# A change to a kernel

A Trainium2 kernel in Tile for eight cores. Each change is traced through the code before it is run; then its result is given, and at the end why.

## The inputs

From the reference program:

~~~python
D_MODEL = 1024
BATCH = 1
SEQ = 512
DEPTH = 2
N_A_LAYERS = DEPTH // 2
N_B_LAYERS = DEPTH - N_A_LAYERS
SSM_EXPAND = 2
SSM_D_INNER = SSM_EXPAND * D_MODEL
SSM_HEAD_DIM = 64
SSM_HEADS = SSM_D_INNER // SSM_HEAD_DIM
SSM_GROUPS = 4
SSM_HEADS_PER_GROUP = SSM_HEADS // SSM_GROUPS
SSM_STATE = 128
SSM_CONV = 4
SSM_CHUNK = 128
SSM_CONV_DIM = SSM_D_INNER + 2 * SSM_GROUPS * SSM_STATE
SSM_IN_DIM = 2 * SSM_D_INNER + 2 * SSM_GROUPS * SSM_STATE + SSM_HEADS
SB_HEADS = 16
SB_HEAD_DIM = 64
SB_WIDTH = SB_HEADS * SB_HEAD_DIM
SB_BLOCK = 128
D_FF = 2816
FFN_CONV = 3
PLE_DIM = 256
NORM_EPS = 1e-6
SSM_NORM_EPS = 1e-5
kernel_name = "yoco_mamba2_stickbreak_hybrid"
~~~

The reference program's inputs, by name, type and shape, before any split over the cores:

~~~text
x: bfloat16 [1, 512, 1024]
p: bfloat16 [2, 1, 512, 256]
attn_norm: bfloat16 [2, 1024]
ffn_norm: bfloat16 [2, 1024]
ple_norm: bfloat16 [2, 1024]
ssm_in_proj: bfloat16 [1, 1024, 5152]
ssm_conv_w: bfloat16 [1, 4, 3072]
ssm_conv_b: bfloat16 [1, 3072]
ssm_dt_bias: bfloat16 [1, 32]
ssm_a_log: bfloat16 [1, 32]
ssm_d: bfloat16 [1, 32]
ssm_norm: bfloat16 [1, 2048]
ssm_out_proj: bfloat16 [1, 2048, 1024]
kv_norm: bfloat16 [1024]
w_kv: bfloat16 [1024, 2048]
w_q: bfloat16 [1, 1024, 1024]
w_o: bfloat16 [1, 1024, 1024]
ffn_up: bfloat16 [2, 1024, 5632]
ffn_conv_w: bfloat16 [2, 3, 5632]
ffn_conv_b: bfloat16 [2, 5632]
ffn_down: bfloat16 [2, 2816, 1024]
ple_gate: bfloat16 [2, 1024, 1024]
ple_proj: bfloat16 [2, 256, 1024]
final_norm: bfloat16 [1024]
~~~

## The kernel

This version passes the check below.

~~~python
import numpy as np
import ml_dtypes
import concourse.bass as bass
from concourse import mybir
ALL8 = ("core_a", "core_b", "hbm")
G = [list(range(8))]
BF = mybir.dt.bfloat16
FH = mybir.dt.float16
F32 = mybir.dt.float32
A = mybir.ActivationFunctionType
OP = mybir.AluOpType
NCH = 2
TT = 4 // NCH
T = 128 * TT
N = 16 * TT
FW = 1026
def input_shard_spec():
    return {
        "ssm_dt_bias": (None, ALL8),
        "ssm_a_log": (None, ALL8),
        "ssm_d": (None, ALL8),
        "ssm_norm": (None, ALL8),
        "ssm_out_proj": (None, ALL8, None),
        "w_q": (None, None, ALL8),
        "w_o": (None, ALL8, None),
        "ffn_down": (None, ALL8, None),
    }
def _consts():
    i = np.arange(128)
    p, f = i[:, None], i[None, :]
    cols = {
        "ident": (p == f),
        "tri_le": (p <= f),
        "tri_gt": (p > f),
        "mask": np.where(p <= f, -1e30, 0.0),
        "pair": (p % 16 == f % 16) & (p // 32 == f // 32),
        "sel": (p % 16 == np.arange(16)[None, :]),
    }
    off, parts, o = {}, [], 0
    for k, v in cols.items():
        v = np.asarray(v, dtype=np.float32)
        off[k] = (o, v.shape[1])
        o += v.shape[1]
        parts.append(v)
    return off, np.concatenate(parts, axis=1).astype(ml_dtypes.bfloat16)
def kernel(tc, ins, outs):
    nc = tc.nc
    off, table = _consts()
    ctab = nc.inline_tensor(table, name="consts")
    pidv = nc.sync.partition_id()
    pid = nc.sync.snap(pidv)
    grp = nc.sync.snap(pidv // 2)
    out = outs[0]
    with tc.sbuf_pool(name="w", bufs=1) as W, tc.sbuf_pool(name="s", bufs=2) as S, tc.psum_pool(name="ps", bufs=8) as PS:
        def ps(shape, dt=F32):
            return PS.tile(shape, dt, name="ps", tag="ps")
        def wt(name, shape, dt=BF, tag=None):
            return W.tile(shape, dt, name=name, tag=tag or name)
        ld = nc.sync.dma_start
        qa = nc.scalar.dma_start
        qp = nc.gpsimd.dma_start
        xt = wt("xt", [128, 4, 1024])
        cst = wt("cst", [128, table.shape[1]])
        for t in range(4):
            qa(out=xt[:, t, :], in_=ins["x"][0, t * 128:(t + 1) * 128, :])
            if t == 1:
                qa(out=cst[:], in_=ctab[:, :])
        uni = wt("uni", [128, 2, 128])
        nc.gpsimd.memset(uni[:, 0], 1.0)
        nc.gpsimd.memset(uni[:, 1], 1.0 / 1024)
        def C(k):
            if k in ("ones", "mean"):
                return uni[:, 0 if k == "ones" else 1]
            o, w = off[k]
            return cst[:, o:o + w]
        prm = wt("prm", [66, 128])
        for nm, r in (("attn_norm", 0), ("ffn_norm", 16), ("ple_norm", 32)):
            qa(out=prm[r:r + 16, :], in_=ins[nm].rearrange("l (k p) -> (l k) p", p=128))
        for nm, r in (("kv_norm", 48), ("final_norm", 56)):
            qa(out=prm[r:r + 8, :], in_=ins[nm].rearrange("(k p) -> k p", p=128))
        qa(out=prm[64:66, :], in_=ins["ssm_norm"][0].rearrange("(i p) -> i p", p=128))
        hv = wt("hv", [128, 16])
        qp(out=hv[:, 0:4], in_=ins["ssm_dt_bias"][0:1, :].to_broadcast([128, 4]))
        qp(out=hv[:, 4:8], in_=ins["ssm_a_log"][0:1, :].to_broadcast([128, 4]))
        dsk = ins["ssm_d"][0].rearrange("(i h) -> h i", h=2)
        for h in range(2):
            qp(out=hv[h * 64:(h + 1) * 64, 8:10], in_=dsk[h:h + 1, :].to_broadcast([64, 2]))
        w_in = wt("w_in", [128, 8, 768])
        w_dt = wt("w_dt", [128, 8, 4])
        ipj = ins["ssm_in_proj"][0].rearrange("(k p) c -> p k c", p=128)
        ld(out=w_dt[:], in_=ipj[:, :, bass.ds(pid * 4 + 5120, 4)])
        ld(out=w_in[:, :, 256:384], in_=ipj[:, :, bass.ds(grp * 128 + 4096, 128)])
        ld(out=w_in[:, :, 384:512], in_=ipj[:, :, bass.ds(grp * 128 + 4608, 128)])
        ld(out=w_in[:, :, 0:256], in_=ipj[:, :, bass.ds(pid * 256 + 2048, 256)])
        cwr = wt("cwr", [5, 512])
        for r0, r1, src in ((0, 4, ins["ssm_conv_w"][0]), (4, 5, ins["ssm_conv_b"])):
            ld(out=cwr[r0:r1, 0:256], in_=src[:, bass.ds(pid * 256, 256)])
            ld(out=cwr[r0:r1, 256:512].rearrange("k (b n) -> k b n", b=2),
               in_=src[:, 2048:3072].rearrange("k (b m) -> k b m", b=2)[:, :, bass.ds(grp * 128, 128)])
        ld(out=w_in[:, :, 512:768], in_=ipj[:, :, bass.ds(pid * 256, 256)])
        w_out = wt("w_out", [128, 2, 1024])
        ld(out=w_out[:], in_=ins["ssm_out_proj"][0].rearrange("(i p) c -> p i c", p=128))
        xo, po = [], []
        for c in range(NCH):
            x_ = wt(f"xo{c}", [N, 1024], tag=f"xo{c}")
            ld(out=x_[:], in_=ins["x"][0, c * T:(c + 1) * T, :].rearrange("(t m) f -> t m f", m=128)[:, bass.ds(pid * 16, 16), :])
            xo.append(x_)
        fw = wt("fw", [8, 2, 352])
        ld(out=fw[0:6], in_=ins["ffn_conv_w"].rearrange("l k (g c) -> (l k) g c", g=2)[:, :, bass.ds(pid * 352, 352)])
        ld(out=fw[6:8], in_=ins["ffn_conv_b"].rearrange("l (g c) -> l g c", g=2)[:, :, bass.ds(pid * 352, 352)])
        w_up, w_dn, w_pg, w_pp = [], [], [], []
        def load_ffn(l):
            u = wt(f"w_up{l}", [128, 8, 704], tag=("w_up0", "w_in")[l])
            src = ins["ffn_up"][l].rearrange("(k p) c -> p k c", p=128)
            for k in range(0, 8, 4):
                for g in range(2):
                    ld(out=u[:, k:k + 4, g * 352:(g + 1) * 352], in_=src[:, k:k + 4, bass.ds(pid * 352 + g * 2816, 352)])
            w_up.append(u)
            d = wt(f"w_dn{l}", [128, 3, 1024], tag=("w_dn0", "w_qkv")[l])
            for j in range(3):
                n = 128 if j < 2 else 96
                ld(out=d[0:n, j, :], in_=ins["ffn_down"][l, j * 128:j * 128 + n, :])
            w_dn.append(d)
            g = wt(f"w_pg{l}", [128, 8, 1024], tag="w_pg")
            src = ins["ple_gate"][l].rearrange("(k p) c -> p k c", p=128)
            for k in range(0, 8, 2):
                ld(out=g[:, k:k + 2, :], in_=src[:, k:k + 2, :])
            w_pg.append(g)
            pp = wt(f"w_pp{l}", [128, 2, 1024])
            ld(out=pp[:], in_=ins["ple_proj"][l].rearrange("(k p) c -> p k c", p=128))
            w_pp.append(pp)
        load_ffn(0)
        for c in range(NCH):
            p_ = wt(f"po{c}", [N, 2, 256])
            for l in range(2):
                ld(out=p_[:, l, :], in_=ins["p"][l, 0, c * T:(c + 1) * T, :].rearrange("(t m) f -> t m f", m=128)[:, bass.ds(pid * 16, 16), :])
            po.append(p_)
        w_qkv = wt("w_qkv", [128, 8, 384])
        kvs = ins["w_kv"].rearrange("(k p) c -> p k c", p=128)
        ld(out=w_qkv[:, :, 0:128], in_=ins["w_q"][0].rearrange("(k p) c -> p k c", p=128))
        ld(out=w_qkv[:, :, 128:256], in_=kvs[:, :, bass.ds(pid * 128, 128)])
        ld(out=w_qkv[:, :, 256:384], in_=kvs[:, :, bass.ds(pid * 128 + 1024, 128)])
        wqh = wt("wqh", [128, 8, 384], FH, tag="xt")
        w_o = wt("w_o", [128, 1024])
        ld(out=w_o[:], in_=ins["w_o"][0])
        load_ffn(1)
        idh = wt("idh", [128, 128], FH)
        nc.gpsimd.tensor_copy(idh[:], C("ident"))
        prmT = wt("prmT", [128, 66], F32)
        pg64 = wt("pg64", [128, 24], F32)
        cwT = wt("cwT", [128, 4, 5], F32)
        hvf = wt("hvf", [128, 16], F32)
        aneg = wt("aneg", [128, 4], F32)
        fwT = wt("fwT", [128, 2, 3, 8], F32)
        dgc = wt("dgc", [128, 4, 4, 128], tag="dg1")
        dgD = wt("dgD", [128, 2, 128])
        w_outh = wt("w_outh", [128, 2, 1024], FH)
        dgf = []
        def params_a():
            pt = ps([128, 66], BF)
            nc.tensor.transpose(pt[:], prm[:], C("ident")[0:66, 0:66])
            nc.vector.tensor_copy(prmT[:], pt[:])
        def params_h():
            nc.vector.tensor_copy(hvf[:, 0:10], hv[:, 0:10])
            nc.scalar.activation(aneg[:], hvf[:, 4:8], A.Exp)
            nc.vector.tensor_scalar(aneg[:], aneg[:], -1.0, None, OP.mult)
        def params_b():
            pt = ps([128, 4, 5])
            for j in range(4):
                nc.tensor.matmul(pt[:, j, :], cwr[:, j * 128:(j + 1) * 128], C("ident")[0:5, 0:5], start=True, stop=True)
            nc.vector.tensor_copy(cwT[:], pt[:])
            for j in (2, 3, 0, 1):
                nc.gpsimd.tensor_tensor(dgc[:, j], C("ident").unsqueeze(1).to_broadcast([128, 4, 128]), cwT[:, j, 0:4].unsqueeze(2).to_broadcast([128, 4, 128]), OP.mult)
            nc.gpsimd.tensor_tensor(dgD[:], C("ident").unsqueeze(1).to_broadcast([128, 2, 128]), hvf[:, 8:10].unsqueeze(2).to_broadcast([128, 2, 128]), OP.mult)
            nc.gpsimd.tensor_scalar(pg64[:, 0:16], prmT[:, 32:48], 1.0 / 64, None, OP.mult)
            nc.gpsimd.tensor_scalar(pg64[:, 16:24], prmT[:, 56:64], 1.0 / 64, None, OP.mult)
        def out_params():
            for i in range(2):
                nc.gpsimd.tensor_scalar(w_outh[:, i, :], w_out[:, i, :], prmT[:, 64 + i:65 + i], None, OP.mult)
        def ffn_params():
            pt = ps([128, 2, 3, 8])
            for gv in range(2):
                for j in range(3):
                    n = 128 if j < 2 else 96
                    nc.tensor.matmul(pt[0:n, gv, j, :], fw[:, gv, j * 128:j * 128 + n], C("ident")[0:8, 0:8], start=True, stop=True)
            for p0, p1, j0, j1 in ((0, 128, 0, 2), (0, 96, 2, 3)):
                nc.vector.tensor_copy(fwT[p0:p1, :, j0:j1], pt[p0:p1, :, j0:j1])
        def ffn_diag(l):
            d = wt(f"dgf{l}", [128, 6, 3, 128], tag=f"dg{l}")
            for gv in range(2):
                for j in range(3):
                    n = 128 if j < 2 else 96
                    nc.gpsimd.tensor_tensor(d[0:n, gv * 3 + j], C("ident")[0:n].unsqueeze(1).to_broadcast([n, 3, 128]),
                                            fwT[0:n, gv, j, l * 3:l * 3 + 3].unsqueeze(2).to_broadcast([n, 3, 128]), OP.mult)
            dgf.append(d)
        def qkv_params():
            for k in range(8):
                nc.gpsimd.tensor_scalar(wqh[:, k, 0:128], w_qkv[:, k, 0:128], prmT[:, 8 + k:9 + k], 0.125, OP.mult, OP.mult)
                nc.gpsimd.tensor_scalar(wqh[:, k, 128:384], w_qkv[:, k, 128:384], prmT[:, 48 + k:49 + k], None, OP.mult)
        def gain(r):
            return prmT[:, r:r + 8]
        I32 = mybir.dt.int32
        def rsqrt(x, shape, out_=None):
            g = S.tile(shape, F32, name="rq_g")
            e = S.tile(shape, F32, name="rq_e")
            y = out_ if out_ is not None else S.tile(shape, F32, name="rq_y")
            nc.vector.tensor_scalar(g[:].bitcast(I32), x[:].bitcast(I32), -0.5, 1594952294.0, OP.mult, OP.add)
            nc.vector.tensor_tensor(e[:], g[:], g[:], OP.mult)
            nc.vector.tensor_tensor(e[:], e[:], x[:], OP.mult)
            nc.vector.scalar_tensor_tensor(e[:], in0=e[:], scalar=-2.25332035, in1=e[:], op0=OP.add, op1=OP.mult)
            nc.vector.scalar_tensor_tensor(y[:], in0=e[:], scalar=2.28252904, in1=g[:], op0=OP.add, op1=OP.mult)
            return y
        marks = {}
        def st(lat, need=(), **eng):
            return lat, need, eng
        def run(flows):
            free = {}
            live = []
            for f in flows:
                try:
                    live.append([f, 0.0, next(f)])
                except StopIteration:
                    pass
            while live:
                best = None
                for i, (f, ready, (lat, need, eng)) in enumerate(live):
                    if any(n not in marks for n in need):
                        continue
                    t0 = max([ready] + [marks[n] for n in need] + [free.get(e, 0.0) for e in eng])
                    if best is None or t0 < best[0] - 1e-9:
                        best = (t0, i)
                assert best is not None, [x[2] for x in live]
                t0, i = best
                f, _, (lat, need, eng) = live[i]
                for e, b in eng.items():
                    free[e] = t0 + b
                run.now = t0 + max([lat] + list(eng.values()))
                live[i][1] = run.now
                try:
                    live[i][2] = next(f)
                except StopIteration:
                    live.pop(i)
        def mark(k):
            marks[k] = run.now
        hx = [wt(f"hx{c}", [128, 8, T], FH, tag=f"agr_k{c}") for c in range(NCH)]
        def stage0(c):
            yield st(1.1, act=1.1 * (TT + 1) // 2, dve=1.1 * TT // 2)
            ss = S.tile([128, TT], F32, name="ss")
            for t in range(TT):
                xs = xt[:, c * TT + t, :]
                junk = W.tile([128, 1024], BF, name="junk", tag=f"dec{2 + t % 2}")
                if (c * TT + t) % 2 == 0:
                    nc.scalar.activation(junk[:], xs, A.Square, accum_out=ss[:, t:t + 1])
                else:
                    nc.vector.scalar_tensor_tensor(junk[:], in0=xs, scalar=1.0, in1=xs, op0=OP.mult, op1=OP.mult, accum_out=ss[:, t:t + 1])
            if c == 0:
                params_a()
            yield st(1.4 + 0.2 * TT, dve=1.0)
            nc.vector.tensor_scalar(ss[:], ss[:], 1.0 / 1024, 1e-6, OP.mult, OP.add)
            rs = rsqrt(ss, [128, TT])
            dg = S.tile([128, TT, 128], FH, name="dgx", tag="cd")
            for t in range(TT):
                nc.vector.tensor_scalar(dg[:, t, :], C("ident"), rs[:, t:t + 1], None, OP.mult)
            for t in range(TT):
                yield st(1.2, pe=0.6, act=0.7, dve=0.6)
                for hf in range(2):
                    pt = ps([128, 4, 128])
                    for k in range(4):
                        nc.tensor.matmul(pt[:, k, :], xt[:, c * TT + t, (hf * 4 + k) * 128:(hf * 4 + k + 1) * 128], dg[:, t, :], start=True, stop=True)
                    if hf == 0:
                        nc.vector.tensor_tensor(hx[c][:, 0:4, t * 128:(t + 1) * 128], pt[:], gain(0)[:, 0:4].unsqueeze(2).to_broadcast([128, 4, 128]), OP.mult)
                    else:
                        for k in range(4):
                            nc.scalar.mul(hx[c][:, 4 + k, t * 128:(t + 1) * 128], pt[:, k, :], gain(4)[:, k:k + 1])
        ux = [wt(f"ux{c}", [128, 4, 3 + T], FH, tag=f"uf{c}") for c in range(NCH)]
        xsl = [wt(f"xsl{c}", [128, 4, T], FH, tag=f"agr_f{c}") for c in range(NCH)]
        zs = [wt(f"zs{c}", [128, 2, T], FH, tag=f"rcv_d{c}") for c in range(NCH)]
        dtt = [wt(f"dtt{c}", [128, TT, 4], F32) for c in range(NCH)]
        ahl = [wt(f"ahl{c}", [128, 2, TT, 4]) for c in range(NCH)]
        eD, eA = {}, {}
        def decay(c):
            yield st(0.5, pe=0.3, dve=0.3)
            if c == 0:
                params_h()
            pd = ps([128, TT, 4])
            for t in range(TT):
                for k in range(8):
                    nc.tensor.matmul(pd[:, t, :], hx[c][:, k, t * 128:(t + 1) * 128], w_dt[:, k, :], start=(k == 0), stop=(k == 7))
            sh = [128, TT, 4]
            v, e, q, y, r = (S.tile(sh, F32, name=f"sp_{n}") for n in "veqyr")
            nc.vector.tensor_tensor(v[:], pd[:], hvf[:, 0:4].unsqueeze(1).to_broadcast(sh), OP.add)
            nc.vector.scalar_tensor_tensor(e[:], in0=v[:], scalar=-1.0, in1=v[:], op0=OP.mult, op1=OP.min)
            nc.scalar.activation(e[:], e[:], A.Exp)
            yield st(2.2, dve=1.2)
            nc.vector.tensor_scalar(q[:], e[:], -0.07330983, 0.25271385, OP.mult, OP.add)
            nc.vector.tensor_tensor(q[:], q[:], e[:], OP.mult)
            nc.vector.scalar_tensor_tensor(q[:], in0=q[:], scalar=-0.48601312, in1=e[:], op0=OP.add, op1=OP.mult)
            nc.vector.scalar_tensor_tensor(y[:], in0=q[:], scalar=0.99958982, in1=e[:], op0=OP.add, op1=OP.mult)
            nc.scalar.activation(r[:], y[:], A.Exp, scale=-1.0)
            nc.vector.scalar_tensor_tensor(r[:], in0=e[:], scalar=1.0, in1=r[:], op0=OP.add, op1=OP.mult)
            nc.vector.scalar_tensor_tensor(y[:], in0=y[:], scalar=-1.0, in1=r[:], op0=OP.add, op1=OP.add)
            nc.vector.scalar_tensor_tensor(dtt[c][:], in0=v[:], scalar=0.0, in1=y[:], op0=OP.max, op1=OP.add)
            ad = S.tile(sh, F32, name="ad")
            nc.vector.tensor_tensor(ad[:], dtt[c][:], aneg[:].unsqueeze(1).to_broadcast(sh), OP.mult)
            nc.vector.tensor_copy(ahl[c][:, 0], ad[:])
            nc.vector.tensor_tensor(ahl[c][:, 1], ad[:], ahl[c][:, 0], OP.subtract)
            for t in range(TT):
                yield st(0.8, dve=0.7)
                rhs = S.tile([128, 2, 4, 128], BF, name="rhs")
                for i in range(2):
                    nc.vector.tensor_tensor(rhs[:, i], C("tri_le").unsqueeze(1).to_broadcast([128, 4, 128]),
                                            ahl[c][:, i, t, :].unsqueeze(2).to_broadcast([128, 4, 128]), OP.mult)
                yield st(1.6, pe=1.0, act=1.0)
                both = wt(f"dec{c * TT + t}", [128, 2, 4, 128], FH)
                for nm, dd, mat, d in (("eD", eD, "tri_gt", both[:, 0]), ("eA", eA, "ones", both[:, 1])):
                    if nm == "eA" and c == 0 and t == 0:
                        continue
                    p = ps([128, 4, 128])
                    for i in range(2):
                        nc.tensor.matmul(p[:], C(mat), rhs[:, i], start=(i == 0), stop=(i == 1))
                    nc.scalar.activation(d, p[:], A.Exp)
                    dd[c, t] = d
            mark(f"dec{c}")
        PM = 0.53 * T / 1000
        def in_proj(c):
            alldec = [f"dec{i}" for i in range(NCH)]
            for j in (2, 3, 0, 1):
                yield st(8 * PM + 0.4, pe=8 * PM, dve=0.3, need=[f"hx{c}"] + ([f"ux{c - 1}"] if c else []))
                u = ux[c][:, j, :]
                if c == 0:
                    nc.gpsimd.memset(u[:, 0:3], 0.0)
                else:
                    nc.scalar.copy(u[:, 0:3], ux[c - 1][:, j, T:T + 3])
                p = ps([128, T])
                for k in range(8):
                    nc.tensor.matmul(p[:], w_in[:, k, j * 128:(j + 1) * 128], hx[c][:, k, :], start=(k == 0), stop=(k == 7))
                nc.vector.tensor_copy(u[:, 3:], p[:])
            mark(f"ux{c}")
            for j in (2, 3, 0, 1):
                yield st(0.5, pe=4 * PM, act=0.3, need=alldec + ["cw"])
                p = ps([128, T])
                for k in range(4):
                    nc.tensor.matmul(p[:], dgc[:, j, k, :], ux[c][:, j, k:k + T], start=(k == 0), stop=(k == 3))
                nc.scalar.activation(xsl[c][:, j, :], p[:], A.Silu, bias=cwT[:, j, 4:5])
            for j in range(2):
                yield st(8 * PM + 0.4, pe=8 * PM, act=0.3)
                p = ps([128, T])
                for k in range(8):
                    nc.tensor.matmul(p[:], w_in[:, k, 512 + j * 128:512 + (j + 1) * 128], hx[c][:, k, :], start=(k == 0), stop=(k == 7))
                nc.scalar.activation(zs[c][:, j, :], p[:], A.Silu)
        state = wt("state", [128, 4, 64], F32)
        stateb = wt("stateb", [128, 4, 64], FH)
        snd1 = [wt(f"snd1{c}", [128, TT, FW], FH, tag=f"snd{c}") for c in range(NCH)]
        rcv1 = [wt(f"rcv1{c}", [128, TT, FW], FH, tag=f"rcv_o{c}") for c in range(NCH)]
        def ssd(c, t):
            first, last = (c == 0 and t == 0), (c == NCH - 1 and t == TT - 1)
            it = c * TT + t
            sl = slice(t * 128, (t + 1) * 128)
            Bt, Ct = xsl[c][:, 2, sl], xsl[c][:, 3, sl]
            yield st(1.3, pe=0.3, dve=0.9, act=0.2, pool=1.1)
            if not first:
                cd = S.tile([128, 4, 128], FH, name="cd")
                nc.vector.tensor_tensor(cd[:], eA[c, t], Ct.unsqueeze(1).to_broadcast([128, 4, 128]), OP.mult)
            pC = ps([128, 128])
            nc.tensor.matmul(pC[:], Bt, Ct, start=True, stop=True)
            pt = ps([128, 384], FH)
            for j in (0, 1, 2):
                nc.tensor.transpose(pt[:, j * 128:(j + 1) * 128], xsl[c][:, j, sl], idh[:])
            cbm = S.tile([128, 128], FH, name="cbm")
            nc.vector.tensor_tensor(cbm[:], pC[:], C("tri_le"), OP.mult)
            xr = S.tile([128, 4, 64], FH, name="xr")
            nc.vector.tensor_tensor(xr[:], pt[:, 0:256].rearrange("p (h d) -> p h d", h=4), dtt[c][:, t, :].unsqueeze(2).to_broadcast([128, 4, 64]), OP.mult)
            M = S.tile([128, 4, 128], FH, name="M")
            nc.vector.tensor_tensor(M[:], eD[c, t], cbm[:].unsqueeze(1).to_broadcast([128, 4, 128]), OP.mult)
            if not last:
                bt = S.tile([128, 128], FH, name="bt", tag="xr2")
                nc.scalar.copy(bt[:], pt[:, 256:384])
                yield st(0.9, pe=0.15, dve=0.8, act=0.2, need=[f"ssd{it - 1}"] if it else [])
                xrd = S.tile([128, 4, 64], FH, name="xrd", tag="hn")
                nc.vector.tensor_tensor(xrd[:], xr[:], eD[c, t][:, :, 127:128].to_broadcast([128, 4, 64]), OP.mult)
                pS = ps([128, 4, 64])
                nc.tensor.matmul(pS[:], bt[:], xrd[:], start=True, stop=True)
            yield st(0.6, pe=0.6, dve=0.4, need=[f"ssd{it - 1}"] if it else [])
            py = ps([128, 2, 128])
            for i in range(2):
                nc.tensor.matmul(py[:, i, :], dgD[:, i, :], xsl[c][:, i, sl], start=True, stop=False)
                for h in (2 * i, 2 * i + 1):
                    o = py[(h % 2) * 64:(h % 2) * 64 + 64, i, :]
                    nc.tensor.matmul(o, xr[:, h, :], M[:, h, :], start=False, stop=first)
                    if not first:
                        nc.tensor.matmul(o, stateb[:, h, :], cd[:, h, :], start=False, stop=True)
            g = S.tile([128, 2, 128], FH, name="g")
            nc.vector.tensor_tensor(g[:], py[:], zs[c][:, :, sl], OP.mult)
            if not last:
                if first:
                    nc.vector.tensor_copy(state[:], pS[:])
                else:
                    nc.vector.tensor_tensor(state[:], state[:], eA[c, t][:, :, 127:128].to_broadcast([128, 4, 64]), OP.mult)
                    nc.vector.tensor_tensor(state[:], state[:], pS[:], OP.add)
                nc.vector.tensor_copy(stateb[:], state[:])
            mark(f"ssd{it}")
            yield st(1.5, pe=1.1, dve=1.0, act=0.8)
            g2 = S.tile([128, 2, 128], BF, name="g2")
            nc.scalar.activation(g2[:], g[:], A.Square)
            for hf in range(2):
                p = ps([128, 512])
                for i in range(2):
                    nc.tensor.matmul(p[:], g[:, i, :], w_outh[:, i, hf * 512:(hf + 1) * 512], start=(i == 0), stop=(i == 1))
                if hf == 0:
                    nc.scalar.copy(snd1[c][:, t, 0:512], p[:])
                else:
                    nc.vector.tensor_copy(snd1[c][:, t, 512:1024], p[:])
            pq = ps([128, 2])
            for i in range(2):
                nc.tensor.matmul(pq[:, 0:1], g2[:, i, :], C("ones")[:, 0:1], start=(i == 0), stop=(i == 1))
            s2 = snd1[c][:, t, 1024:1026].bitcast(BF)
            nc.vector.tensor_copy(s2[:, 0:1], pq[:, 0:1])
            nc.vector.tensor_tensor(s2[:, 1:2], pq[:, 0:1], s2[:, 0:1], OP.subtract)
        XT = 2.6 + 0.003 * T
        def a2a(c, snd, rcv):
            with tc.collective(replica_groups=G, shared_outs=[rcv[:]], sems=1, stream=f"c{c}") as cc:
                inc = cc.remote_dma_broadcast_einops(rcv[:].rearrange("p t f -> p (t f)"), snd[:].rearrange("p t f -> p (t f)"),
                                                     remote_sem=cc.sems[0], rearrange="R (S a) f -> S (R a) f")
                cc.wait_inc(cc.sems[0], inc, acquire=[rcv[:]])
        def gather(c, snd, rcv):
            with tc.collective(replica_groups=G, shared_outs=[rcv], sems=1, stream=f"c{c}") as cc:
                inc = cc.remote_dma_broadcast_einops(rcv, snd, remote_sem=cc.sems[0], repeat="R p f -> S p R f")
                cc.wait_inc(cc.sems[0], inc, acquire=[rcv])
        h = [wt(f"h{c}", [128, 8, N], F32) for c in range(NCH)]
        def fold(c, rcv, sel, residual):
            hp = ps([128, 8, N])
            for k in range(8):
                if residual == "x":
                    nc.tensor.matmul(hp[:, k, :], xo[c][:, k * 128:(k + 1) * 128], C("ident")[0:N, 0:N], start=True, stop=False)
                for t in range(TT):
                    nc.tensor.matmul(hp[:, k, t * 16:(t + 1) * 16], rcv[:, t, k * 128:(k + 1) * 128], sel[:, t, :] if sel is not None else C("sel"),
                                     start=(residual != "x"), stop=(residual != "x" or t == TT - 1))
            if residual == "x":
                nc.vector.tensor_copy(h[c][:], hp[:])
            else:
                nc.vector.tensor_tensor(h[c][:], h[c][:], hp[:], OP.add)
        def fold1(c):
            yield st(2.2, pe=0.1, dve=1.3)
            pr = ps([128, TT])
            for i in range(2):
                nc.tensor.matmul(pr[:], C("pair"), rcv1[c][:, :, 1024 + i:1025 + i].bitcast(BF)[:, :, 0], start=(i == 0), stop=(i == 1))
            rs = S.tile([128, TT], F32, name="rs1")
            nc.vector.tensor_scalar(rs[:], pr[:], 1.0 / 512, 1e-5, OP.mult, OP.add)
            rs = rsqrt(rs, [128, TT])
            sel = S.tile([128, TT, 16], FH, name="selr")
            for t in range(TT):
                nc.vector.tensor_scalar(sel[:, t, :], C("sel"), rs[:, t:t + 1], None, OP.mult)
            yield st(1.0, pe=0.4, dve=0.3)
            fold(c, rcv1[c], sel, "x")
        def sumsq(c):
            sq = S.tile([128, 8, N], BF, name="sq")
            nc.scalar.activation(sq[:], h[c][:], A.Square)
            return sq
        def rowscale(c, sq, scale=1.0):
            pr = ps([128, N])
            for k in range(8):
                nc.tensor.matmul(pr[:], C("mean"), sq[:, k, :], start=(k == 0), stop=(k == 7))
            rs = S.tile([128, N], F32, name="rs")
            nc.vector.tensor_scalar(rs[:], pr[:], scale ** -2, 1e-6 * scale ** -2, OP.mult, OP.add)
            return rsqrt(rs, [128, N])
        agb = {}
        def norm_gather(c, nm, grow):
            snd = wt(f"ags_{nm}{c}", [128, 8, N], FH)
            rcv = wt(f"agr_{nm}{c}", [128, 8, 8, N], FH, tag=f"agr_{nm[0]}{c}")
            yield st(2.8, pe=0.15, act=0.3, dve=1.5)
            sq = sumsq(c)
            src = h[c]
            if grow is not None:
                src = S.tile([128, 8, N], F32, name="hg")
                nc.gpsimd.tensor_tensor(src[:], h[c][:], gain(grow).unsqueeze(2).to_broadcast([128, 8, N]), OP.mult)
            rs = rowscale(c, sq)
            nc.vector.tensor_tensor(snd[:], src[:], rs[:].unsqueeze(1).to_broadcast([128, 8, N]), OP.mult)
            gather(c, snd[:].rearrange("p k n -> p (k n)"), rcv[:].rearrange("p r k n -> p r (k n)"))
            agb[nm, c] = rcv
            yield st(XT)
        def mov(nm, c, k):
            return agb[nm, c][:, :, k, :].rearrange("p r (t a) -> p t r a", t=TT)
        uf = [[wt(f"uf{l}{c}", [128, 6, 2 + T], FH, tag=f"uf{c}") for c in range(NCH)] for l in range(2)]
        act = [[wt(f"act{l}{c}", [128, 3, T], FH, tag=f"act{c}") for c in range(NCH)] for l in range(2)]
        def ffn(l, c, nm):
            def up(j, gv):
                n = 128 if j < 2 else 96
                u = uf[l][c][0:n, gv * 3 + j, :]
                if c == 0:
                    nc.gpsimd.memset(u[:, 0:2], 0.0)
                else:
                    nc.scalar.copy(u[:, 0:2], uf[l][c - 1][0:n, gv * 3 + j, T:T + 2])
                p = ps([128, T])
                for k in range(8):
                    nc.tensor.matmul(p[0:n, :].rearrange("p (t r a) -> p t r a", t=TT, r=8), w_up[l][:, k, gv * 352 + j * 128:gv * 352 + j * 128 + n], mov(nm, c, k), start=(k == 0), stop=(k == 7))
                if gv == 0:
                    nc.scalar.copy(u[:, 2:], p[0:n, :])
                else:
                    nc.vector.tensor_copy(u[:, 2:], p[0:n, :])
            def conv(j, gv):
                n = 128 if j < 2 else 96
                p = ps([128, T])
                for k in range(3):
                    nc.tensor.matmul(p[0:n, :], dgf[l][0:n, gv * 3 + j, k, 0:n], uf[l][c][0:n, gv * 3 + j, k:k + T], start=(k == 0), stop=(k == 2))
                return p
            def glu(j):
                n = 128 if j < 2 else 96
                pg = conv(j, 0)
                pv = conv(j, 1)
                sg = S.tile([128, T], FH, name="sg")
                nc.scalar.activation(sg[0:n], pg[0:n, :], A.Silu, bias=fwT[0:n, 0, j, 6 + l:7 + l])
                nc.vector.scalar_tensor_tensor(act[l][c][0:n, j, :], in0=pv[0:n, :], scalar=fwT[0:n, 1, j, 6 + l:7 + l], in1=sg[0:n], op0=OP.add, op1=OP.mult)
            for j in range(3):
                for gv in range(2):
                    yield st(8 * PM, pe=8 * PM, act=0.3 * (1 - gv), dve=0.3 * gv, need=[f"uf{l}{c - 1}"] if c else [])
                    up(j, gv)
                if j == 2:
                    mark(f"uf{l}{c}")
                if j:
                    yield st(6 * PM, pe=6 * PM, act=0.3, dve=0.4)
                    glu(j - 1)
            yield st(6 * PM + 0.7, pe=6 * PM, act=0.3, dve=0.4)
            glu(2)
        def proj_send(c, nm, parts):
            snd = wt(f"snd_{nm}{c}", [128, TT, 1024], FH, tag=f"snd{c}")
            rcv = wt(f"rcv_{nm}{c}", [128, TT, 1024], FH, tag=f"rcv_{nm[:2]}{c}")
            for t in range(TT):
                yield st(len(parts) * 0.52 + 0.3, pe=len(parts) * 0.52, act=0.5, dve=0.6)
                for hf in range(2):
                    p = ps([128, 512])
                    for i, (lhs, rhs) in enumerate(parts):
                        nc.tensor.matmul(p[:], lhs(t), rhs(hf), start=(i == 0), stop=(i == len(parts) - 1))
                    if hf == 0:
                        nc.scalar.copy(snd[:, t, 0:512], p[:])
                    else:
                        nc.vector.tensor_copy(snd[:, t, 512:1024], p[:])
            a2a(c, snd, rcv)
            yield st(XT + 0.6)
            return rcv
        def ffn_down(l, c):
            parts = []
            for j in range(3):
                n = 128 if j < 2 else 96
                parts.append((lambda t, j=j, n=n: act[l][c][0:n, j, t * 128:(t + 1) * 128],
                              lambda hf, j=j, n=n: w_dn[l][0:n, j, hf * 512:(hf + 1) * 512]))
            return (yield from proj_send(c, f"dn{l}", parts))
        pj = {}
        def ple_proj(l, c):
            yield st(1.5, pe=0.5, act=0.5)
            pt = ps([128, 2, N], BF)
            for k in range(2):
                nc.tensor.transpose(pt[:, k, :], po[c][:, l, k * 128:(k + 1) * 128], C("ident")[0:N, 0:N])
            pT = S.tile([128, 2, N], FH, name="pT")
            nc.scalar.copy(pT[:], pt[:])
            pp = ps([128, 8, N])
            for j in range(8):
                for k in range(2):
                    nc.tensor.matmul(pp[:, j, :], w_pp[l][:, k, j * 128:(j + 1) * 128], pT[:, k, :], start=(k == 0), stop=(k == 1))
            r = wt(f"pj{l}{c}", [128, 8, N], FH)
            nc.scalar.mul(r[:], pp[:], 0.5)
            pj[l, c] = r
        def ple(l, c, rcv):
            yield st(1.6, pe=0.3, act=0.3, dve=0.7)
            fold(c, rcv, None, "h")
            hn = S.tile([128, 8, N], FH, name="hn", tag="hn")
            nc.vector.tensor_tensor(hn[:], h[c][:], pg64[:, 8 * l:8 * l + 8].unsqueeze(2).to_broadcast([128, 8, N]), OP.mult)
            sq = sumsq(c)
            hp = S.tile([128, 8, N], F32, name="hp")
            nc.gpsimd.tensor_tensor(hp[:], h[c][:], pj[l, c][:], OP.add)
            yield st(2.2, pe=64 * 0.06 * N / 64 + 0.3, dve=1.2)
            rs = rowscale(c, sq, 64.0)
            pg = ps([128, 8, N])
            for j in range(8):
                for k in range(8):
                    nc.tensor.matmul(pg[:, j, :], w_pg[l][:, k, j * 128:(j + 1) * 128], hn[:, k, :], start=(k == 0), stop=(k == 7))
            yield st(1.7, dve=0.8, act=0.3)
            tg = S.tile([128, 8, N], F32, name="tg", tag="hg")
            nc.vector.tensor_tensor(tg[:], pg[:], rs[:].unsqueeze(1).to_broadcast([128, 8, N]), OP.mult)
            th = S.tile([128, 8, N], FH, name="thp")
            nc.scalar.activation(th[:], tg[:], A.Tanh, scale=0.5)
            nc.vector.tensor_tensor(th[:], th[:], pj[l, c][:], OP.mult)
            nc.vector.tensor_tensor(h[c][:], hp[:], th[:], OP.add)
        qT = [wt(f"qT{c}", [128, T], FH) for c in range(NCH)]
        kT = wt("kT", [128, 512], FH)
        vv = wt("vv", [128, 4, 128], FH)
        oT = [wt(f"oT{c}", [128, T], FH) for c in range(NCH)]
        def qkv(c):
            vT = S.tile([128, T], FH, name="vT", tag="sg")
            for j, dst in ((0, qT[c][:]), (1, kT[:, c * T:(c + 1) * T]), (2, vT[:])):
                yield st(8 * PM, pe=8 * PM, act=0.3)
                p = ps([128, T])
                for k in range(8):
                    nc.tensor.matmul(p[:].rearrange("p (t r a) -> p t r a", t=TT, r=8), wqh[:, k, j * 128:(j + 1) * 128], mov("kv", c, k), start=(k == 0), stop=(k == 7))
                nc.scalar.copy(dst, p[:])
            yield st(0.8, pe=0.1 * TT, dve=0.3)
            pv = ps([128, TT, 128], FH)
            for t in range(TT):
                nc.tensor.transpose(pv[:, t, :], vT[:, t * 128:(t + 1) * 128], idh[:])
            nc.vector.tensor_copy(vv[:, c * TT:(c + 1) * TT, :], pv[:])
            mark(f"kv{c}")
        def attn(c):
            units = [(t, q_) for t in range(TT) for q_ in range(2)]
            LL = {t: (c * TT + t + 1) * 128 for t in range(TT)}
            wvs = {}
            for u in units:
                t, q_ = u
                L, hs = LL[t], slice(q_ * 64, q_ * 64 + 64)
                yield st(1.0 if u != units[-1] else 2.5, pe=0.3, act=2 * L * 0.001 + 0.2, dve=L * 0.0034 + 0.2, need=[f"kv{c - 1}"] if c else [])
                pz = ps([128, 512])
                nc.tensor.matmul(pz[:, 0:L], qT[c][hs, t * 128:(t + 1) * 128], kT[hs, 0:L], start=True, stop=False)
                nc.tensor.matmul(pz[:, L - 128:L], C("ident"), C("mask"), start=False, stop=True)
                kp = W.tile([128, 512], F32, name="kp", tag=f"dec{units.index(u) % 2}")
                nc.scalar.activation(kp[:, 0:L], pz[:, 0:L], A.Tanh, scale=0.5)
                nc.scalar.activation(kp[:, 0:L], kp[:, 0:L], A.Copy, bias=0.5, scale=-0.5)
                P = W.tile([128, 513], F32, name="P", tag=f"dec{2 + units.index(u) % 2}")
                nc.gpsimd.memset(P[:, L:L + 1], 1.0)
                nc.vector.tensor_tensor_scan(P[:, 0:L][:, ::-1], kp[:, 0:L][:, ::-1], kp[:, 0:L][:, ::-1], 1.0, OP.mult, OP.bypass)
                wv = W.tile([128, 512], FH, name="wv", tag=f"wv{units.index(u) % 4}")
                nc.vector.tensor_tensor(wv[:, 0:L], P[:, 1:L + 1], P[:, 0:L], OP.subtract)
                wvs[u] = wv
            po_ = ps([128, T])
            for u in units:
                t, q_ = u
                nb, hs = LL[t] // 128, slice(q_ * 64, q_ * 64 + 64)
                yield st(0.8 if u != units[-1] else 1.6, pe=0.14 * nb, act=0.5)
                pw = ps([128, 4, 128], FH)
                for b in range(nb):
                    nc.tensor.transpose(pw[:, b, :], wvs[u][:, b * 128:(b + 1) * 128], idh[:])
                wT = S.tile([128, 4, 128], FH, name="wT")
                nc.scalar.copy(wT[:, 0:nb], pw[:, 0:nb])
                for b in range(nb):
                    nc.tensor.matmul(po_[hs, t * 128:(t + 1) * 128], vv[:, b, hs], wT[:, b, :], start=(b == 0), stop=(b == nb - 1))
            nc.vector.tensor_copy(oT[c][:], po_[:])
            return (yield from proj_send(c, "o", [(lambda t: oT[c][:, t * 128:(t + 1) * 128], lambda hf: w_o[:, hf * 512:(hf + 1) * 512])]))
        def final(c):
            yield st(1.5, pe=0.4, dve=0.4, act=0.3)
            hn = S.tile([128, 8, N], FH, name="hn", tag="hn")
            nc.vector.tensor_tensor(hn[:], h[c][:], pg64[:, 16:24].unsqueeze(2).to_broadcast([128, 8, N]), OP.mult)
            sq = sumsq(c)
            pr = ps([N, 1])
            for k in range(8):
                nc.tensor.matmul(pr[:], sq[:, k, :], C("mean")[:, 0:1], start=(k == 0), stop=(k == 7))
            pt = ps([N, 1024], FH)
            for k in range(8):
                nc.tensor.transpose(pt[:, k * 128:(k + 1) * 128], hn[:, k, :], idh[:])
            yield st(2.2, act=0.6, dve=1.8)
            rs = S.tile([N, 1], F32, name="rsf")
            nc.vector.tensor_scalar(rs[:], pr[:], 1.0 / 4096, 1e-6 / 4096, OP.mult, OP.add)
            rs = rsqrt(rs, [N, 1])
            snd = wt(f"fs{c}", [N, 1024], BF, tag=f"xo{c}")
            rcv = wt(f"fr{c}", [N, 8, 1024], tag=("w_up0", "w_in", "xt", "w_pg")[c])
            nc.scalar.mul(snd[:, 0:512], pt[:, 0:512], rs[:, 0:1])
            nc.vector.tensor_scalar(snd[:, 512:1024], pt[:, 512:1024], rs[:, 0:1], None, OP.mult)
            gather(c, snd[:], rcv[:])
            for t in range(TT):
                tt = c * TT + t
                nc.sync.dma_start(out=out[0, tt * 128:(tt + 1) * 128, :].rearrange("(r a) f -> a r f", r=8), in_=rcv[t * 16:(t + 1) * 16])
        def chunk(c):
            yield from in_proj(c)
            for t in range(TT):
                yield from ssd(c, t)
            a2a(c, snd1[c], rcv1[c])
            yield from ple_proj(0, c)
            yield st(XT - 1.5)
            yield from fold1(c)
            yield from norm_gather(c, "f0", 16)
            yield from ffn(0, c, "f0")
            r = yield from ffn_down(0, c)
            yield from ple(0, c, r)
            yield from norm_gather(c, "kv", None)
            yield from qkv(c)
            r = yield from attn(c)
            yield st(0.6, pe=0.3, dve=0.3)
            fold(c, r, None, "h")
            yield from norm_gather(c, "f1", 24)
            yield from ffn(1, c, "f1")
            r = yield from ffn_down(1, c)
            yield from ple(1, c, r)
            yield from final(c)
        def pre(c):
            yield from stage0(c)
            mark(f"hx{c}")
            yield from decay(c)
        def prep():
            yield st(0.5, pe=0.2, dve=0.3, need=[f"hx{NCH - 1}"])
            params_b()
            mark("cw")
            yield st(2.0, need=[f"dec{NCH - 1}"])
            out_params()
            yield st(6.0)
            yield st(0.5, pe=0.2, dve=0.2)
            ffn_params()
            ffn_diag(0)
            yield st(1.0, need=[f"ssd{NCH * TT - 1}"])
            ffn_diag(1)
            yield st(1.0, need=["uf00"])
            qkv_params()
            yield st(1.0, need=["uf00"])
            for c in range(NCH):
                yield from ple_proj(1, c)
        run.now = 0.0
        with tc.manual_schedule(engines={mybir.EngineType.PE, mybir.EngineType.Activation, mybir.EngineType.DVE}):
            run([pre(c) for c in range(NCH)] + [chunk(c) for c in range(NCH)] + [prep()])
~~~

## The check

Each version is built for the chip and then run in the instruction-level simulator with its race detector on. The run must end, and the outputs must be finite and agree with the reference within bounds. A version can fail by a data race, a semaphore race, a deadlock, NaN or inf, wrong values, a read of memory that it has not written, or a refusal by the build. The simulator fills memory that was never written with NaN and refuses most reads of bytes that still belong to an earlier tile. Tile gives a tile its slot at its first write; tiles of one tag take their slots in the order in which the code first writes them, while other ready work may be reordered; a deadlock over slots is found when the kernel is built. The race detector takes semaphore waits and drains, with what follows from them, as order. Queue order serves between TensorE's matmuls and transposes, except in the row-tile case below; on another engine it does not order a compute instruction's write after an earlier compute instruction's read, whatever the distance. It also counts as data races, when nothing orders them, two engines on one PSUM bank and 32-partition quadrant, reads included; two matmuls from different row tiles of one tiling mode into one bank and quadrant; and two Pool instructions in which different Q7 cores both read or both write the same 16 partitions, the cores being counted from each operand's start partition. A wait on an engine's compute instruction covers its earlier compute instructions. Most reads of SBUF or PSUM bytes last written under another tensor's name are refused, padding included.

## Change 1, to the kernel above

~~~diff
--- before.py
+++ after.py
@@ -61,9 +61,9 @@
         qp = nc.gpsimd.dma_start
         xt = wt("xt", [128, 4, 1024])
         cst = wt("cst", [128, table.shape[1]])
-        for t in range(4):
-            qa(out=xt[:, t, :], in_=ins["x"][0, t * 128:(t + 1) * 128, :])
-            if t == 1:
+        for t0, t1 in ((0, 1), (1, 2), (2, 4)):
+            qa(out=xt[:, t0:t1, :], in_=ins["x"][0, t0 * 128:t1 * 128, :].rearrange("(t p) f -> p t f", p=128))
+            if t1 == 2:
                 qa(out=cst[:], in_=ctab[:, :])
         uni = wt("uni", [128, 2, 128])
         nc.gpsimd.memset(uni[:, 0], 1.0)
@@ -74,17 +74,23 @@
             o, w = off[k]
             return cst[:, o:o + w]
         prm = wt("prm", [66, 128])
-        for nm, r in (("attn_norm", 0), ("ffn_norm", 16), ("ple_norm", 32)):
-            qa(out=prm[r:r + 16, :], in_=ins[nm].rearrange("l (k p) -> (l k) p", p=128))
-        for nm, r in (("kv_norm", 48), ("final_norm", 56)):
-            qa(out=prm[r:r + 8, :], in_=ins[nm].rearrange("(k p) -> k p", p=128))
-        qa(out=prm[64:66, :], in_=ins["ssm_norm"][0].rearrange("(i p) -> i p", p=128))
         hv = wt("hv", [128, 16])
+        cwr = wt("cwr", [5, 512])
+        qp(out=prm[0:16, :], in_=ins["attn_norm"].rearrange("l (k p) -> (l k) p", p=128))
         qp(out=hv[:, 0:4], in_=ins["ssm_dt_bias"][0:1, :].to_broadcast([128, 4]))
         qp(out=hv[:, 4:8], in_=ins["ssm_a_log"][0:1, :].to_broadcast([128, 4]))
-        dsk = ins["ssm_d"][0].rearrange("(i h) -> h i", h=2)
-        for h in range(2):
-            qp(out=hv[h * 64:(h + 1) * 64, 8:10], in_=dsk[h:h + 1, :].to_broadcast([64, 2]))
+        ppid = nc.gpsimd.partition_id()
+        pid_p, grp_p = nc.gpsimd.snap(ppid), nc.gpsimd.snap(ppid // 2)
+        for r0, r1, src in ((0, 4, ins["ssm_conv_w"][0]), (4, 5, ins["ssm_conv_b"])):
+            qp(out=cwr[r0:r1, 0:256], in_=src[:, bass.ds(pid_p * 256, 256)])
+            qp(out=cwr[r0:r1, 256:512].rearrange("k (b n) -> k b n", b=2),
+               in_=src[:, 2048:3072].rearrange("k (b m) -> k b m", b=2)[:, :, bass.ds(grp_p * 128, 128)])
+        qp(out=hv[:, 8:12], in_=ins["ssm_d"][0:1, :].to_broadcast([128, 4]))
+        for nm, r in (("ffn_norm", 16), ("ple_norm", 32)):
+            qp(out=prm[r:r + 16, :], in_=ins[nm].rearrange("l (k p) -> (l k) p", p=128))
+        for nm, r in (("kv_norm", 48), ("final_norm", 56)):
+            qp(out=prm[r:r + 8, :], in_=ins[nm].rearrange("(k p) -> k p", p=128))
+        qp(out=prm[64:66, :], in_=ins["ssm_norm"][0].rearrange("(i p) -> i p", p=128))
         w_in = wt("w_in", [128, 8, 768])
         w_dt = wt("w_dt", [128, 8, 4])
         ipj = ins["ssm_in_proj"][0].rearrange("(k p) c -> p k c", p=128)
@@ -92,11 +98,6 @@
         ld(out=w_in[:, :, 256:384], in_=ipj[:, :, bass.ds(grp * 128 + 4096, 128)])
         ld(out=w_in[:, :, 384:512], in_=ipj[:, :, bass.ds(grp * 128 + 4608, 128)])
         ld(out=w_in[:, :, 0:256], in_=ipj[:, :, bass.ds(pid * 256 + 2048, 256)])
-        cwr = wt("cwr", [5, 512])
-        for r0, r1, src in ((0, 4, ins["ssm_conv_w"][0]), (4, 5, ins["ssm_conv_b"])):
-            ld(out=cwr[r0:r1, 0:256], in_=src[:, bass.ds(pid * 256, 256)])
-            ld(out=cwr[r0:r1, 256:512].rearrange("k (b n) -> k b n", b=2),
-               in_=src[:, 2048:3072].rearrange("k (b m) -> k b m", b=2)[:, :, bass.ds(grp * 128, 128)])
         ld(out=w_in[:, :, 512:768], in_=ipj[:, :, bass.ds(pid * 256, 256)])
         w_out = wt("w_out", [128, 2, 1024])
         ld(out=w_out[:], in_=ins["ssm_out_proj"][0].rearrange("(i p) c -> p i c", p=128))
@@ -156,12 +157,12 @@
         dgD = wt("dgD", [128, 2, 128])
         w_outh = wt("w_outh", [128, 2, 1024], FH)
         dgf = []
-        def params_a():
-            pt = ps([128, 66], BF)
-            nc.tensor.transpose(pt[:], prm[:], C("ident")[0:66, 0:66])
-            nc.vector.tensor_copy(prmT[:], pt[:])
+        def params_a(n, skip=0):
+            pt = ps([128, n], BF)
+            nc.tensor.transpose(pt[:], prm[0:n, :], C("ident")[0:n, 0:n])
+            nc.vector.tensor_copy(prmT[:, skip:n], pt[:, skip:n])
         def params_h():
-            nc.vector.tensor_copy(hvf[:, 0:10], hv[:, 0:10])
+            nc.vector.tensor_copy(hvf[:, 0:8], hv[:, 0:8])
             nc.scalar.activation(aneg[:], hvf[:, 4:8], A.Exp)
             nc.vector.tensor_scalar(aneg[:], aneg[:], -1.0, None, OP.mult)
         def params_b():
@@ -171,12 +172,15 @@
             nc.vector.tensor_copy(cwT[:], pt[:])
             for j in (2, 3, 0, 1):
                 nc.gpsimd.tensor_tensor(dgc[:, j], C("ident").unsqueeze(1).to_broadcast([128, 4, 128]), cwT[:, j, 0:4].unsqueeze(2).to_broadcast([128, 4, 128]), OP.mult)
+            for h in range(2):
+                nc.gpsimd.tensor_copy(hvf[h * 64:(h + 1) * 64, 8:10], hv[h * 64:(h + 1) * 64, 8:12].rearrange("p (i h) -> p h i", h=2)[:, h, :])
             nc.gpsimd.tensor_tensor(dgD[:], C("ident").unsqueeze(1).to_broadcast([128, 2, 128]), hvf[:, 8:10].unsqueeze(2).to_broadcast([128, 2, 128]), OP.mult)
+        def out_params():
+            params_a(66, 16)
             nc.gpsimd.tensor_scalar(pg64[:, 0:16], prmT[:, 32:48], 1.0 / 64, None, OP.mult)
             nc.gpsimd.tensor_scalar(pg64[:, 16:24], prmT[:, 56:64], 1.0 / 64, None, OP.mult)
-        def out_params():
             for i in range(2):
-                nc.gpsimd.tensor_scalar(w_outh[:, i, :], w_out[:, i, :], prmT[:, 64 + i:65 + i], None, OP.mult)
+                nc.scalar.mul(w_outh[:, i, :], w_out[:, i, :], prmT[:, 64 + i:65 + i])
         def ffn_params():
             pt = ps([128, 2, 3, 8])
             for gv in range(2):
@@ -254,7 +258,7 @@
                 else:
                     nc.vector.scalar_tensor_tensor(junk[:], in0=xs, scalar=1.0, in1=xs, op0=OP.mult, op1=OP.mult, accum_out=ss[:, t:t + 1])
             if c == 0:
-                params_a()
+                params_a(16)
             yield st(1.4 + 0.2 * TT, dve=1.0)
             nc.vector.tensor_scalar(ss[:], ss[:], 1.0 / 1024, 1e-6, OP.mult, OP.add)
             rs = rsqrt(ss, [128, TT])
@@ -399,7 +403,7 @@
                     nc.vector.tensor_tensor(state[:], state[:], pS[:], OP.add)
                 nc.vector.tensor_copy(stateb[:], state[:])
             mark(f"ssd{it}")
-            yield st(1.5, pe=1.1, dve=1.0, act=0.8)
+            yield st(1.5, pe=1.1, dve=1.0, act=0.8, need=["wo"])
             g2 = S.tile([128, 2, 128], BF, name="g2")
             nc.scalar.activation(g2[:], g[:], A.Square)
             for hf in range(2):
@@ -512,7 +516,7 @@
                 nc.vector.scalar_tensor_tensor(act[l][c][0:n, j, :], in0=pv[0:n, :], scalar=fwT[0:n, 1, j, 6 + l:7 + l], in1=sg[0:n], op0=OP.add, op1=OP.mult)
             for j in range(3):
                 for gv in range(2):
-                    yield st(8 * PM, pe=8 * PM, act=0.3 * (1 - gv), dve=0.3 * gv, need=[f"uf{l}{c - 1}"] if c else [])
+                    yield st(8 * PM, pe=8 * PM, act=0.3 * (1 - gv), dve=0.3 * gv, need=[f"dg{l}"] + ([f"uf{l}{c - 1}"] if c else []))
                     up(j, gv)
                 if j == 2:
                     mark(f"uf{l}{c}")
@@ -559,8 +563,9 @@
             r = wt(f"pj{l}{c}", [128, 8, N], FH)
             nc.scalar.mul(r[:], pp[:], 0.5)
             pj[l, c] = r
+            mark(f"pj{l}{c}")
         def ple(l, c, rcv):
-            yield st(1.6, pe=0.3, act=0.3, dve=0.7)
+            yield st(1.6, pe=0.3, act=0.3, dve=0.7, need=[f"pj{l}{c}"])
             fold(c, rcv, None, "h")
             hn = S.tile([128, 8, N], FH, name="hn", tag="hn")
             nc.vector.tensor_tensor(hn[:], h[c][:], pg64[:, 8 * l:8 * l + 8].unsqueeze(2).to_broadcast([128, 8, N]), OP.mult)
@@ -587,7 +592,7 @@
         def qkv(c):
             vT = S.tile([128, T], FH, name="vT", tag="sg")
             for j, dst in ((0, qT[c][:]), (1, kT[:, c * T:(c + 1) * T]), (2, vT[:])):
-                yield st(8 * PM, pe=8 * PM, act=0.3)
+                yield st(8 * PM, pe=8 * PM, act=0.3, need=["wqh"])
                 p = ps([128, T])
                 for k in range(8):
                     nc.tensor.matmul(p[:].rearrange("p (t r a) -> p t r a", t=TT, r=8), wqh[:, k, j * 128:(j + 1) * 128], mov("kv", c, k), start=(k == 0), stop=(k == 7))
@@ -682,19 +687,23 @@
             mark(f"hx{c}")
             yield from decay(c)
         def prep():
-            yield st(0.5, pe=0.2, dve=0.3, need=[f"hx{NCH - 1}"])
+            yield st(0.5, pe=0.2, dve=0.3, need=["hx0"])
             params_b()
             mark("cw")
-            yield st(2.0, need=[f"dec{NCH - 1}"])
+            yield st(3.0, pe=0.1, act=2.0, dve=0.2, need=["ux0"])
             out_params()
-            yield st(6.0)
+            mark("wo")
+            yield st(3.0)
             yield st(0.5, pe=0.2, dve=0.2)
             ffn_params()
             ffn_diag(0)
+            mark("dg0")
             yield st(1.0, need=[f"ssd{NCH * TT - 1}"])
             ffn_diag(1)
+            mark("dg1")
             yield st(1.0, need=["uf00"])
             qkv_params()
+            mark("wqh")
             yield st(1.0, need=["uf00"])
             for c in range(NCH):
                 yield from ple_proj(1, c)
~~~

### Trace

1. The diff, in order.
- x loads: four DMAs on the ScalarE queue become three, the last filling `xt[:, 2:4, :]`; `cst` still follows the second.
- `prm`, `hv` and `cwr` now load on the Pool queue, with the core id snapped there; `ssm_d` lands raw in `hv[:, 8:12]`.
- `params_a(n, skip)` transposes 16 rows first and all 66 later.
- `params_h` copies columns 0:8 only. Two Pool copies, on partitions 0:64 and 64:128, fill `hvf[:, 8:10]`.
- `pg64` moves to `out_params`. `w_outh` moves from Pool to ScalarE.
- New marks `wo`, `dg0`, `dg1`, `wqh`, `pj..` come with needs. `prep` starts at `hx0`, then waits for `ux0`.

2. x load. `"(t p) f -> p t f"` on rows 256 to 511 gives [128, 2, 1024], the shape of `xt[:, 2:4, :]`. Row 256 + 128t + p goes to partition p, slot 2 + t, as before. Closed by shape.

3. Pool loads. Are the registers on the right engine? `pid_p` and `grp_p` come from `nc.gpsimd.partition_id()` and are used only in `qp` calls. `cwr[0:4, 0:256]` has columns pid*256, and the two blocks at 2048 and 2560 plus grp*128 fill 256:512. All five rows and 512 columns are written. dtypes match, so no cast arises, and Pool-issued DMAs may carry irregular patterns. `cwr` is a single-tag tile whose declaration only moves.

4. The D values. A core's shard of `ssm_d` is 32/8 = 4 values. `hv[.., 8:12].rearrange("p (i h) -> p h i", h=2)[:, h, :]` picks 8+h and 10+h, so i = 0, 1 with index 2i+h. The old `"(i h) -> h i"` gave the same. Values and shape [64, 2] agree.

5. `prmT` coverage. The first call writes columns 0:16; stage0 reads `gain(0)[:, 0:4]` and `gain(4)[:, k:k+1]` for k = 0..3, thus 0..7. The second call writes 16:66 from `pt[:, 16:66]`. Readers of 16 and up: `pg64` (32:48, 56:64) and `w_outh` (64, 65), after it in the same function; `gain(16)` after `fold1`, thus after an ssd that needs `wo`; `qkv_params` at 8..15 and 48..55, later in `prep`. The transposes are `prm[0:n]` against an n by n identity with bf16 output, legal in PSUM; 128 by 66 bf16 is 132 bytes, one bank. No unwritten column is read.

6. `hvf` coverage. `params_h` writes 0:8 and reads 0:8; `decay` reads 0:4 through `hvf[:, 0:4]`. Columns 8:10 come from the Pool copies, traced before the `dgD` multiply. `dgD` is read by the first ssd, which follows convs needing `cw`. All named bytes have a writer first.

7. Does the trace-time scheduler stall? `cw` needs `hx0`, marked by `pre(0)`. `wo` needs `ux0`, marked after four in_proj trips that need only `hx0`. The convs need both `dec` marks and `cw`. `ssd` needs `wo`. `dg0` follows `wo` by delays. `dg1` needs `ssd3`, free of `dg0`. `wqh` needs `uf00`, whose `ffn(0, 0)` needs `dg0`. `pj1c` comes last and `ple(1, c)` needs it; `pj0c` is marked in the chunk before `ple(0, c)`. No cycle, so the assertion holds.

8. Slots. `dgf1` shares tag `dg1` with `dgc`; it is first written after `ssd3`, when all eight conv groups that read `dgc` have been traced. `wqh` shares `xt`, read for the last time in stage0. The second `params_a` takes one PSUM slot and frees it by the DVE copy beside it. Nothing that the change adds holds a slot across a later need of its own engine.

9. `nc.scalar.mul(w_outh[:, i, :], w_out[:, i, :], prmT[:, 64+i:65+i])` is a per-partition fp32 scale, the form stage0 already has, here on SBUF operands. Legal.

10. The Pool copies. For h = 1, `nc.gpsimd.tensor_copy(hvf[64:128, 8:10], hv[64:128, ...])` starts at partition 64. Counted from the operand's start, core 0 takes partitions 64 to 79, core 1 takes 80 to 95, up to core 3 at 112 to 127. Every neighbouring full-width Pool instruction has core 4 on 64 to 79. Is it ordered with them? After it, `dgD` reads `hvf[:, 8:10]`, a RAW dependency for which Tile gives a wait; that wait covers the copies and orders Pool work queued behind it.

11. Before it, in traced order, stands the fourth multiply, `dgc[:, 1]`: it reads `C("ident")` and `cwT` and writes `dgc` over 128 partitions. The h = 1 copy takes its data only from the `hv` DMA; it shares no bytes with `dgc`. Nor does h = 0. Unless something orders the two, core 0 may read and write 64 to 79 while core 4 is still doing so for the multiply. The Trainium skill states that consecutive Pool instructions are not a barrier between cores. If Tile moves the copies earlier, the neighbour can be the `idh` copy or a `uni` memset, also full width and also without a shared byte.

12. Do the bytes have to overlap? The check's wording names the same 16 partitions, and names read against read, which byte overlap alone would never make a race. On that wording the pair counts. If overlap in bytes is meant, the RAW wait of step 10 would close it. In the code before the change every Pool compute operand starts at partition 0, so this start at 64 is new.

13. Weighing: values, coverage, marks and slots close. The one open place is the Pool copy that starts at partition 64 and shares no bytes with the full-width Pool instruction in front of it. The forecast is a data race there; the remaining doubt is how the detector reads partitions against bytes.

Verdict before the run: it fails with a data race (chance of passing: 36 in 100).

### Result

The version passed the check.

## Why change 1 passed

A near version read memory that it had not written, or went out of bounds:

~~~text
concourse.bass_interp.WorkerFailure: Worker process crashed during simulation: 1 (exit code 1), 2 (exit code 1), 3 (exit code 1), 4 (exit code 1), 5 (exit code 1), 6 (exit code 1), 7 (exit code 1), 8 (exit code 1)
Worker 1 raised RuntimeError: Attempt to read data for sbuf tensor w_outh_203 (id: 40) accessed memory that's uninitialized
(The other workers' errors are in this exception's `raised`, and on stderr.)
~~~

From that version to this one:

~~~diff
--- before.py
+++ after.py
@@ -404,5 +404,5 @@
                 nc.vector.tensor_copy(stateb[:], state[:])
             mark(f"ssd{it}")
-            yield st(1.5, pe=1.1, dve=1.0, act=0.8)
+            yield st(1.5, pe=1.1, dve=1.0, act=0.8, need=["wo"])
             g2 = S.tile([128, 2, 128], BF, name="g2")
             nc.scalar.activation(g2[:], g[:], A.Square)
@@ -517,5 +517,5 @@
             for j in range(3):
                 for gv in range(2):
-                    yield st(8 * PM, pe=8 * PM, act=0.3 * (1 - gv), dve=0.3 * gv, need=[f"uf{l}{c - 1}"] if c else [])
+                    yield st(8 * PM, pe=8 * PM, act=0.3 * (1 - gv), dve=0.3 * gv, need=[f"dg{l}"] + ([f"uf{l}{c - 1}"] if c else []))
                     up(j, gv)
                 if j == 2:
@@ -564,6 +564,7 @@
             nc.scalar.mul(r[:], pp[:], 0.5)
             pj[l, c] = r
+            mark(f"pj{l}{c}")
         def ple(l, c, rcv):
-            yield st(1.6, pe=0.3, act=0.3, dve=0.7)
+            yield st(1.6, pe=0.3, act=0.3, dve=0.7, need=[f"pj{l}{c}"])
             fold(c, rcv, None, "h")
             hn = S.tile([128, 8, N], FH, name="hn", tag="hn")
@@ -592,5 +593,5 @@
             vT = S.tile([128, T], FH, name="vT", tag="sg")
             for j, dst in ((0, qT[c][:]), (1, kT[:, c * T:(c + 1) * T]), (2, vT[:])):
-                yield st(8 * PM, pe=8 * PM, act=0.3)
+                yield st(8 * PM, pe=8 * PM, act=0.3, need=["wqh"])
                 p = ps([128, T])
                 for k in range(8):
@@ -692,12 +693,16 @@
             yield st(3.0, pe=0.1, act=2.0, dve=0.2, need=["ux0"])
             out_params()
-            yield st(6.0)
+            mark("wo")
+            yield st(3.0)
             yield st(0.5, pe=0.2, dve=0.2)
             ffn_params()
             ffn_diag(0)
+            mark("dg0")
             yield st(1.0, need=[f"ssd{NCH * TT - 1}"])
             ffn_diag(1)
+            mark("dg1")
             yield st(1.0, need=["uf00"])
             qkv_params()
+            mark("wqh")
             yield st(1.0, need=["uf00"])
             for c in range(NCH):
~~~

The easiest place to break is `w_outh`. `out_params` now fills it on ScalarE with `nc.scalar.mul(w_outh[:, i, :], w_out[:, i, :], ...)`, and `prep` reaches it only after `ux0`. The reader is the last part of `ssd`: `nc.tensor.matmul(p[:], g[:, i, :], w_outh[:, i, hf * 512:(hf + 1) * 512], ...)`.

These are separate generators, and `run` traces whichever has the earliest modelled start. A read traced before its write has no write to wait for, since Tile takes dependencies from the access history.

The near version had no `need=["wo"]` and no `mark("wo")`. All eight workers crashed; the one error printed, worker 1's, is an uninitialized read of `sbuf tensor w_outh_203`. It must be that matmul, since `w_outh` has no other reader. Here the mark follows `out_params()`, and `ssd` cannot continue without it.

The kernel before the change had only `need=[f"dec{NCH - 1}"]` and the modelled delays. No mark tied `ssd` to `out_params` there.

The mark costs no cycle: `wo` needs `ux0`, which `in_proj(0)` marks without any ssd step.

The Pool copies pass too. Their output meets `dgD`'s read of `hvf[:, 8:10]` under a tracked dependency. The pass does not settle the chip.

The trace in hindsight. The forecast of step 13 was wrong. Step 11's remark on bytes stands: the h = 1 copy "shares no bytes" with `dgc`. Step 12 left two readings open, and step 13 chose the one in which the same 16 partitions suffice whatever the bytes. The check lists the Pool case among data races and does not say whether the bytes must meet.

The printed operands bear out step 11's remark on bytes. The h = 1 copy reads `hv` and writes `hvf[64:128, 8:10]`; the `dgc` multiply reads `C("ident")` and `cwT` and writes `dgc`. Apart from the h = 0 copy, which is on the other 64 partitions, no other Pool compute instruction reads `hv` or writes `hvf`. Only `dgD` meets those bytes, and step 10 had already closed that. The pass does not show the rule directly.

Step 5 is incomplete: it orders the writes of `prmT` before `w_outh`, but never orders `w_outh` before its reader in `ssd`. Its list of readers of `prmT` also leaves out `gain(24)`, used by `norm_gather(c, "f1", 24)`, which comes later in the same chunk and so is covered by `wo` too. Step 7 uses `wo` only to look for a stall. The line that kept the version right was therefore named but not credited.

To carry over. When a preparation step moves between generators that a modelled clock interleaves, check for each buffer it fills that a mark made after the write is needed by the first reader. For a Pool operand with a new start partition, look for another Pool instruction in which a different Q7 core reads or writes the same 16 partitions in the same direction, with nothing to order the two.
